# A change to a kernel

A Trainium2 kernel in Tile for eight cores. Each change is traced through the code before it is run; then its result is given, and at the end why.

## The inputs

From the reference program:

~~~python
D_MODEL = 2048
BATCH = 1
SEQ = 256
DEPTH = 1
EPS = 1e-6
N_BRANCH = 3
BRANCH_WIDTH = D_MODEL // 4
SGU_GROUPS = 8
SGU_GROUP_DIM = BRANCH_WIDTH // SGU_GROUPS
SGU_CHUNK = 128
MOBA_HEADS = 8
MOBA_HEAD_DIM = BRANCH_WIDTH // MOBA_HEADS
MOBA_BLOCK = 256
MOBA_TOPK = 3
MOBA_QBLOCK = 64
POOL_WINDOWS = (2, 4, 8, 16)
POOL_GROUPS = 4
POOL_GROUP_DIM = BRANCH_WIDTH // POOL_GROUPS
IN_SPLIT_POINTS = tuple(BRANCH_WIDTH * i for i in range(1, 7))
IN_WIDTH = 6 * BRANCH_WIDTH + N_BRANCH * D_MODEL
D_FF = 11 * D_MODEL // 4
CONV_WIDTH = 3
N_MOD = 6
kernel_name = "hybrid_sgu_moba_pool_block"
_first_inputs = setup_float32
_narrow_inputs = setup_float32
~~~

The reference program's inputs, by name, type and shape, before any split over the cores:

~~~text
x: bfloat16 [1, 256, 2048]
c: bfloat16 [1, 2048]
g_pre_mix: bfloat16 [1, 2048]
g_post_mix: bfloat16 [1, 2048]
g_pre_ffn: bfloat16 [1, 2048]
g_post_ffn: bfloat16 [1, 2048]
w_ada: bfloat16 [1, 2048, 12288]
b_ada: bfloat16 [1, 12288]
w_in: bfloat16 [1, 2048, 9216]
b_in: bfloat16 [1, 9216]
sgu_norm_g: bfloat16 [1, 512]
sgu_w: bfloat16 [1, 8, 128, 128]
sgu_b: bfloat16 [1, 8, 128]
pool_w: bfloat16 [1, 4, 128, 128]
pool_scale: bfloat16 [1, 512]
w_sgu_out: bfloat16 [1, 512, 2048]
w_moba_out: bfloat16 [1, 512, 2048]
w_pool_out: bfloat16 [1, 512, 2048]
w_out: bfloat16 [1, 2048, 2048]
w_up: bfloat16 [1, 2048, 11264]
w_conv: bfloat16 [1, 3, 11264]
b_conv: bfloat16 [1, 11264]
w_down: bfloat16 [1, 5632, 2048]
~~~

## The kernel

This version passes the check below.

~~~python
import ml_dtypes
import numpy as np
import concourse.bass as bass
from concourse import mybir
F32 = mybir.dt.float32
BF = mybir.dt.bfloat16
ACT = mybir.ActivationFunctionType
ALU = mybir.AluOpType
AX = mybir.AxisListType
EPS = 1e-6
ALL = ("core_a", "core_b", "hbm")
GROUPS = [list(range(8))]
def input_shard_spec():
    return {
        "w_sgu_out": (None, None, ALL),
        "w_moba_out": (None, None, ALL),
        "w_pool_out": (None, None, ALL),
        "w_out": (None, ALL, None),
        "w_down": (None, ALL, None),
        "sgu_w": (None, ALL, None, None),
        "sgu_b": (None, ALL, None),
        "sgu_norm_g": (None, ALL),
    }
def _const_tables():
    i = np.arange(128)
    ident = np.eye(128, dtype=np.float32)
    keep = (i[:, None] <= i[None, :]).astype(np.float32)
    k = np.arange(256)
    rel = k[None, :] - (128 + i[:, None])
    dist = np.where(rel <= 0, rel, -1e30).astype(np.float32)
    core = np.zeros((8, 128, 385), np.float32)
    for c in range(8):
        w = (2, 4, 8, 16)[c // 2]
        a = np.zeros((256, 256), np.float32)
        for tt in range(256):
            lo = max(tt + 1 - w, 0)
            a[lo : tt + 1, tt] = 1.0 / min(tt + 1, w)
        a -= np.eye(256, dtype=np.float32)
        core[c, :, 0:128] = a[0:128, 0:128]
        core[c, :, 128:256] = a[0:128, 128:256]
        core[c, :, 256:384] = a[128:256, 128:256]
        core[c, :, 384] = 2.0 ** -(c + 1)
    bf = ml_dtypes.bfloat16
    return ident.astype(bf), np.concatenate([keep, dist], axis=1).astype(bf), core.reshape(1024, 385).astype(bf)
def kernel(tc, ins, outs):
    nc = tc.nc
    V, S, G, T = nc.vector, nc.scalar, nc.gpsimd, nc.tensor
    ident_np, mask_np, core_np = _const_tables()
    ident_t = nc.inline_tensor(ident_np, name="own_ident_tbl")
    mask_t = nc.inline_tensor(mask_np, name="own_mask_tbl")
    core_t = nc.inline_tensor(core_np, name="own_core_tbl")
    x = ins["x"][0]
    w_ada, w_in, w_up, w_down = ins["w_ada"][0], ins["w_in"][0], ins["w_up"][0], ins["w_down"][0]
    b_in, b_ada = ins["b_in"][0], ins["b_ada"][0]
    with (
        tc.sbuf_pool(name="sb", bufs=1) as sb,
        tc.sbuf_pool(name="wk", bufs=2) as wk,
        tc.sbuf_pool(name="wr", bufs=6) as wr,
        tc.sbuf_pool(name="wf", bufs=6) as wf,
        tc.sbuf_pool(name="wc", bufs=6) as wc,
        tc.psum_pool(name="ps", bufs=8) as pp,
    ):
        def bank(shape, dt=F32, name="bank"):
            return pp.tile(shape, dt, name=name, tag="bank")
        chain = []
        def load(out, in_, window=1150000):
            d = nc.sync.dma_start(out=out, in_=in_)
            size = 2 * int(np.prod(out.shape))
            i, total = len(chain), size
            while i and total + chain[i - 1][1] <= window:
                i -= 1
                total += chain[i][1]
            if i:
                tc.add_manual_dep(
                    d.ins, chain[i - 1][0].ins.name,
                    mybir.DependencyInfo(mybir.DependencyClass.Sync, mybir.DependencyReason.DATA),
                    reason="few loads in flight",
                )
            chain.append((d, size))
            return d
        bigA = sb.tile([128, 4096], BF, name="bigA")
        bigB = sb.tile([128, 4096], BF, name="bigB")
        xg = bigA[:].rearrange("p (r f) -> p r f", r=8)
        rs = [bigA[:, 2048 * h : 2048 * h + 2048].rearrange("p (r f) -> p r f", r=8) for h in range(2)]
        y_r = [
            [bigB[:, 512 * (4 * h + b) : 512 * (4 * h + b) + 512].rearrange("p (i f) -> p i f", i=4) for b in range(3)]
            for h in range(2)
        ]
        h2g = [bigB[:, 2048 * h : 2048 * h + 2048].rearrange("p (r f) -> p r f", r=8) for h in range(2)]
        og = h2g
        modg1 = sb.tile([128, 8, 4], F32, name="modg1")
        modg2a = sb.tile([128, 8, 2], F32, name="modg2a")
        modg2b = sb.tile([128, 8, 4], F32, name="modg2b")
        modg3 = sb.tile([128, 8, 2], F32, name="modg3")
        st_r = [sb.tile([128, 8, 6], F32, name=f"st_r{h}") for h in range(2)]
        pr_r = [sb.tile([128, 8, 64], BF, name=f"pr_r{h}") for h in range(2)]
        outs_sh = [bigA, bigB, modg1, modg2a, modg2b, modg3, *st_r, *pr_r]
        wa1 = [wr.tile([128, 8, 256], BF, name=f"wa1_{i}", tag="ring") for i in range(4)]
        wb = [sb.tile([128, 8, 384], BF, name=f"wb{i}", tag=f"wb{i}") for i in range(2)]
        wgt = [[sb.tile([128, 8, 256], BF, name=f"wgt{b}{kk}", tag=f"big{2 * b + kk}") for kk in range(2)] for b in range(3)]
        wbr = [sb.tile([128, 4, 256], BF, name=f"wbr{b}") for b in range(2)]
        wpo = sb.tile([128, 4, 256], BF, name="wpo")
        wou = sb.tile([128, 2, 2048], BF, name="wou", tag="wou")
        hT = sb.tile([128, 16, 256], BF, name="hT", tag="hT")
        xo = sb.tile([128, 512], BF, name="xo")
        xres = [sb.tile([128, 256], BF, name=f"xres{h}") for h in range(2)]
        idt = sb.tile([128, 128], BF, name="idt")
        msk = sb.tile([128, 384], BF, name="msk")
        cort = sb.tile([128, 385], BF, name="cort")
        rows1 = sb.tile([128, 128], BF, name="rows1")
        rows2 = sb.tile([8, 704], BF, name="rows2")
        rows3 = sb.tile([9, 256], BF, name="rows3")
        sgw = sb.tile([128, 128], BF, name="sgw")
        plw = sb.tile([128, 4, 128], BF, name="plw")
        brow = sb.tile([1, 384], BF, name="brow")
        gbc = sb.tile([128, 64], BF, name="gbc")
        gp8 = sb.tile([8, 2, 256], BF, name="gp8")
        ident = idt[:]
        keep = msk[:, 0:128]
        dist = msk[:, 128:384]
        with tc.collective(replica_groups=GROUPS, shared_outs=[t[:] for t in outs_sh], sems=24) as cc, tc.manual_schedule():
            sem_i = [0]
            def send(pieces, dst, **pat):
                sem = cc.sems[sem_i[0]]
                sem_i[0] += 1
                total = 0
                for o, i in pieces:
                    total += cc.remote_dma_broadcast_einops(o, i, remote_sem=sem, **pat)
                cc.wait_inc(sem, total, acquire=[dst])
            def rows_of(ap):
                return ap.rearrange("(r p) -> r p", p=128)
            V.memset(rows1[:], 0.0)
            mhalf = sb.tile([128, 1], F32, name="mhalf")
            V.memset(mhalf[:], -0.5)
            ones = sb.tile([1, 128], BF, name="ones")
            V.memset(ones[:], 1.0)
            S.dma_start(out=rows1[0:16, :], in_=rows_of(ins["c"][0]))
            S.dma_start(out=rows1[16:32, :], in_=rows_of(ins["g_pre_mix"][0]))
            S.dma_start(out=rows1[32:36, :], in_=rows_of(ins["pool_scale"][0]))
            S.dma_start(out=rows1[36:37, :], in_=ins["sgu_b"][0])
            S.dma_start(out=rows1[40:56, :], in_=rows_of(ins["g_pre_ffn"][0]))
            nc.sync.dma_start(out=idt[:], in_=ident_t[:, :])
            load(wpo[:], ins["w_pool_out"][0].rearrange("(g p) n -> p g n", p=128))
            for b, nm in enumerate(("w_sgu_out", "w_moba_out")):
                load(wbr[b][:], ins[nm][0].rearrange("(p i) n -> p i n", i=4))
            pid_sp = nc.sync.partition_id()
            nc.sync.dma_start(
                out=xo[:], in_=x[bass.ds(pid_sp * 32, 32), :].rearrange("t (q f) -> (t q) f", q=4)
            )
            def load_k(t, w, kk, col, n):
                for j in range(2):
                    r0 = 1024 * kk + 512 * j
                    load(
                        t[:, 4 * j : 4 * j + 4, :],
                        w[r0 : r0 + 512, bass.ds(pid_sp * n + col, n)].rearrange("(k p) n -> p k n", p=128),
                    )
            for kk in range(2):
                for m in range(2):
                    load_k(wa1[2 * kk + m], w_ada, kk, 2048 * m, 256)
            for kk in range(2):
                load_k(wb[kk], w_in, kk, 0, 384)
            for b in range(3):
                for kk in range(2):
                    load_k(wgt[b][kk], w_in, kk, 3072 + 2048 * b, 256)
            for n in range(2):
                for k in range(2):
                    load(
                        wou[:, k, 1024 * n : 1024 * n + 1024],
                        ins["w_out"][0, 128 * k : 128 * k + 128, 1024 * n : 1024 * n + 1024],
                    )
            wa2 = []
            for m in (2, 4, 3):
                for kk in range(2):
                    t = wr.tile([128, 8, 256], BF, name=f"wa2_{m}{kk}", tag="ring")
                    load_k(t, w_ada, kk, 2048 * m, 256)
                    wa2.append(t)
            def load_ffn():
                tags = {"A2": "wb0", "B2": "wb1", "A3": "hT", "B3": "wou"}
                for i in range(4):
                    for half, nm in ((0, "A"), (1, "B")):
                        key = f"{nm}{i}"
                        wu[key] = sb.tile([128, 4, 768 - 64 * half], BF, name="wu" + key, tag=tags.get(key, "wu" + key))
                    for j in range(2):
                        for half, nm in ((0, "A"), (1, "B")):
                            r0 = 512 * i + 256 * j
                            load(
                                wu[f"{nm}{i}"][:, 2 * j : 2 * j + 2, 0:704],
                                w_up[r0 : r0 + 256, bass.ds(pid_sp * 704 + 5632 * half, 704)].rearrange(
                                    "(k p) n -> p k n", p=128
                                ),
                            )
                for i in range(6):
                    wd.append(sb.tile([128, 2048], BF, name=f"wd{i}", tag=f"big{i}"))
                load(wd[5][64:128, :], w_down[640:704, :])
                for i in range(5):
                    for n in range(2):
                        s = slice(1024 * n, 1024 * n + 1024)
                        load(wd[i][:, s], w_down[128 * i : 128 * i + 128, s])
                for kk in range(2):
                    t = wr.tile([128, 8, 256], BF, name=f"wa3_{kk}", tag="ring")
                    load_k(t, w_ada, kk, 2048 * 5, 256)
                    wa3.append(t)
            wu, wd, wa3 = {}, [], []
            pid_g = nc.gpsimd.partition_id()
            G.dma_start(out=rows3[0:6, :], in_=b_ada.rearrange("(m n) -> m n", m=6)[:, bass.ds(pid_g * 256, 256)])
            G.dma_start(
                out=rows3[6:9, :], in_=b_in[3072:9216].rearrange("(m n) -> m n", m=3)[:, bass.ds(pid_g * 256, 256)]
            )
            pid_v = nc.vector.partition_id()
            grp = sb.tile([128, 48], F32, name="grp")
            V.tensor_reduce(grp[:, 0:16], ident.rearrange("p (t q) -> p t q", q=8), AX.X, ALU.add)
            V.tensor_reduce(grp[:, 16:48], ident.rearrange("p (t q) -> p t q", q=4), AX.X, ALU.add)
            blk = sb.tile([128, 16, 8], F32, name="blk")
            blk4 = sb.tile([128, 32, 4], F32, name="blk4")
            V.tensor_scalar(
                blk4[:], grp[:, 16:48].rearrange("p (t o) -> p t o", o=1).broadcast_to([128, 32, 4]), 1.0 / 2048.0, None, ALU.mult
            )
            V.tensor_scalar(
                blk[:], grp[:, 0:16].rearrange("p (t o) -> p t o", o=1).broadcast_to([128, 16, 8]), 1.0 / 2048.0, None, ALU.mult
            )
            perm = sb.tile([128, 128], BF, name="perm")
            V.tensor_copy(perm[:].rearrange("p (t q) -> p t q", q=8), ident.rearrange("p (q t) -> p t q", q=8))
            sel = sb.tile([8, 16, 8], BF, name="sel")
            V.tensor_copy(sel[:], idt[0:8, 0:8].rearrange("p (o q) -> p o q", o=1).broadcast_to([8, 16, 8]))
            def rstd_of(var_ap, name):
                ve = wk.tile([128, 1], F32, name="ve", tag="ve_" + name)
                V.tensor_scalar(ve[:], var_ap, EPS, None, ALU.add)
                r = wk.tile([128, 1], F32, name=name, tag=name)
                G.tensor_tensor(r[:], ve[:], mhalf[:], ALU.pow)
                return r
            def token_rstd(src, name, block, width):
                junk = wk.tile([128, width], BF, name="jk", tag="jk")
                s = wk.tile([128, 1], F32, name="s", tag="s_" + name)
                S.activation(junk[:], src, ACT.Square, accum_out=s[:])
                pm = bank([128, 1])
                T.matmul(pm[:], block, s[:], start=True, stop=True)
                return rstd_of(pm[:], name)
            r = token_rstd(xo[:], "rx", blk4[:].rearrange("p t q -> p (t q)"), 512)
            xn = sb.tile([128, 512], BF, name="xn")
            V.tensor_scalar(xn[:], xo[:], r[:, 0:1], None, ALU.mult)
            px = bank([128, 4, 128], BF)
            for i in range(4):
                T.transpose(px[:, i, :], xn[:, 128 * i : 128 * i + 128], ident)
            xs = sb.tile([128, 512], BF, name="xs")
            V.tensor_copy(
                xs[:].rearrange("p (q i t) -> p q i t", q=4, i=4), px[:].rearrange("p i (t q) -> p q i t", q=4)
            )
            send([(xg, xs[:])], xg, repeat="R p f -> S p R f")
            tp = bank([128, 128], BF)
            T.transpose(tp[:], rows1[:], ident)
            vec = sb.tile([128, 56], F32, name="vec")
            V.tensor_copy(vec[:], tp[:, 0:56])
            gpre, psc, sgb, gpre2 = vec[:, 16:32], vec[:, 32:36], vec[:, 36:37], vec[:, 40:56]
            th = sb.tile([128, 16], F32, name="th")
            S.activation(th[:], vec[:, 0:16], ACT.Tanh, scale=0.5)
            cnd = sb.tile([128, 16], F32, name="cnd")
            V.scalar_tensor_tensor(cnd[:], th[:], 1.0, vec[:, 0:16], ALU.add, ALU.mult)
            cond = sb.tile([128, 16], BF, name="cond")
            V.tensor_scalar(cond[:], cnd[:], 0.5, None, ALU.mult)
            t3 = bank([128, 2, 10], BF)
            for e in range(2):
                T.transpose(t3[:, e, 0:9], rows3[:, 128 * e : 128 * e + 128], idt[0:9, 0:9])
            vec3 = sb.tile([128, 9, 2], F32, name="vec3")
            V.tensor_copy(vec3[:].rearrange("p m e -> p e m"), t3[:, :, 0:9])
            bgh = sb.tile([128, 6], F32, name="bgh")
            V.tensor_scalar(bgh[:], vec3[:, 6:9, :].rearrange("p m e -> p (m e)"), 0.5, None, ALU.mult)
            pb = [sb.tile([128, 22, 64], BF, name=f"pb{h}") for h in range(2)]
            G.dma_start(out=brow[:], in_=b_in[bass.ds(pid_g * 384, 384)].rearrange("(o n) -> o n", o=1))
            G.dma_start(out=cort[:], in_=core_t[bass.ds(pid_g * 128, 128), :])
            G.dma_start(out=gbc[:], in_=ins["sgu_norm_g"][0].rearrange("(o n) -> o n", o=1).broadcast_to([128, 64]))
            for h in range(2):
                G.memset(pb[h][:], 0.0)
            def gemv(parts, dst):
                pm = bank([128, 2 * len(parts)])
                last = (1, len(parts) - 1, 1, 7)
                for kk in range(2):
                    for i, (tiles, m) in enumerate(parts):
                        for e in range(2):
                            for k in range(8):
                                T.matmul(
                                    pm[:, 2 * i + e : 2 * i + e + 1],
                                    tiles[kk][:, k, 128 * e : 128 * e + 128],
                                    cond[:, 8 * kk + k : 8 * kk + k + 1],
                                    start=(kk, i, e, k) == (0, 0, 0, 0),
                                    stop=(kk, i, e, k) == last,
                                )
                for i, (tiles, m) in enumerate(parts):
                    V.tensor_tensor(dst[:, 2 * i : 2 * i + 2], pm[:, 2 * i : 2 * i + 2], vec3[:, m, :], ALU.add)
            ml1 = sb.tile([128, 4], F32, name="ml1")
            gemv([((wa1[0], wa1[2]), 0), ((wa1[1], wa1[3]), 1)], ml1)
            send([(modg1[:], ml1[:])], modg1[:], repeat="R p f -> S p R f")
            for n in range(3):
                G.dma_start(
                    out=(msk, sgw, plw)[n][:],
                    in_=(mask_t[:, :], ins["sgu_w"][0, 0], ins["pool_w"][0].rearrange("g (p r) d -> (g p) r d", r=4))[n],
                )
            for n in range(2):
                G.dma_start(out=gp8[:, n, :], in_=ins[("g_post_mix", "g_post_ffn")[n]][0].rearrange("(q f) -> q f", q=8))
            for h in range(2):
                G.dma_start(
                    out=xres[h][:], in_=x[bass.ds(pid_g * 16 + 128 * h, 16), :].rearrange("t (q f) -> (t q) f", q=8)
                )
            G.dma_start(
                out=rows2[0:6, :],
                in_=ins["w_conv"][0].rearrange("v (a n) -> (v a) n", a=2)[:, bass.ds(pid_g * 704, 704)],
            )
            G.dma_start(
                out=rows2[6:8, :], in_=ins["b_conv"][0].rearrange("(a n) -> a n", a=2)[:, bass.ds(pid_g * 704, 704)]
            )
            warm = bank([128, 256])
            for n in range(40):
                T.matmul(warm[:], ident, xs[:, 0:256], start=True, stop=True)
            a1 = sb.tile([128, 8, 2], F32, name="a1")
            V.scalar_tensor_tensor(
                a1[:], modg1[:, :, 2:4], 1.0, gpre.rearrange("p (r e) -> p r e", e=2), ALU.add, ALU.mult
            )
            for j in range(16):
                o = hT[:, j, :].rearrange("p (r t) -> p r t", r=8)
                i = xg[:, :, 32 * j : 32 * j + 32]
                sc, sh = a1[:, j // 2, j % 2 : j % 2 + 1], modg1[:, j // 2, j % 2 : j % 2 + 1]
                if j % 3 == 1:
                    S.activation(o, i, ACT.Identity, bias=sh, scale=sc)
                else:
                    V.tensor_scalar(o, i, sc, sh, ALU.mult, ALU.add)
            sec = [sb.tile([128, 6, 64], BF, name=f"sec{h}") for h in range(2)]
            qT = sb.tile([64, 256], BF, name="qT")
            kT = sb.tile([64, 256], BF, name="kT")
            gu_g = [sb.tile([128, 64], F32, name=f"gug{h}") for h in range(2)]
            gu_b = [sb.tile([128, 64], F32, name=f"gub{h}") for h in range(2)]
            gvv = [sb.tile([128, 2, 64], F32, name=f"gvv{h}") for h in range(2)]
            rot = (pid_v * 6) % 8
            def project(h):
                tok = slice(128 * h, 128 * h + 128)
                pt = bank([128, 384])
                for k in range(16):
                    T.matmul(pt[:], hT[:, k, tok], wb[k // 8][:, k % 8, :], start=k == 0, stop=False)
                T.matmul(pt[:], ones[:], brow[:], start=False, stop=True)
                p6 = pt[:].rearrange("p (s n) -> p s n", n=64)
                V.tensor_copy(pb[h][:, bass.ds(rot + 8, 6), :], p6)
                V.tensor_copy(pb[h][:, bass.ds(rot, 6), :], p6)
                send(
                    [(pr_r[h][:], pb[h][:, 8:16, :].rearrange("p s f -> p (s f)"))], pr_r[h][:],
                    rearrange="R p (S f) -> S p R f",
                )
            def sections(h):
                for s in (1, 0, 2, 3, 5, 4):
                    V.tensor_copy(sec[h][:, s, :], pr_r[h][:, bass.ds((pid_v + 8 * s) // 6, 1), :].rearrange("p o f -> p (o f)"))
                    if s == 1:
                        S.activation(gvv[h][:, 1, :], sec[h][:, 1, :], ACT.Gelu_apprx_tanh)
                    if s == 0:
                        S.activation(gvv[h][:, 0, :], sec[h][:, 0, :], ACT.Gelu_apprx_tanh)
            def sgu_stats(h):
                st = sb.tile([128, 6], F32, name=f"st{h}")
                V.bn_stats(st[:], gvv[h][:, 1, :])
                send([(st_r[h][:], st[:])], st_r[h][:], repeat="R p f -> S p R f")
            def sgu_gates(h):
                V.tensor_tensor(gu_g[h][:], gvv[h][:, 0, :], gbc[:], ALU.mult)
                V.tensor_scalar(gu_b[h][:], gvv[h][:, 0, :], sgb, None, ALU.mult)
            def share_y(h, b, src):
                send([(y_r[h][b], src)], y_r[h][b], repeat="R (p i) f -> S (R p) i f", sizes={"i": 4, "p": 16})
            def qk(h):
                tok = slice(128 * h, 128 * h + 128)
                pq = bank([128, 128], BF)
                T.transpose(pq[:], sec[h][:, 2:4, :].rearrange("p s n -> p (s n)"), ident)
                V.tensor_scalar(qT[:, tok], pq[0:64, :], 0.125, None, ALU.mult)
                V.tensor_copy(kT[:, tok], pq[64:128, :])
            def pool_branch(h):
                po = bank([64, 128])
                if h == 0:
                    T.matmul(po[:], sec[0][:, 5, :], cort[:, 0:128], start=True, stop=True)
                else:
                    T.matmul(po[:], sec[0][:, 5, :], cort[:, 128:256], start=True, stop=False)
                    T.matmul(po[:], sec[1][:, 5, :], cort[:, 256:384], start=False, stop=True)
                yp = sb.tile([64, 128], BF, name=f"yp{h}")
                V.tensor_copy(yp[:], po[:])
                share_y(h, 2, yp[:])
            def moba_scores(h):
                n = 128 * (h + 1)
                sc = bank([128, 256])
                T.matmul(sc[:, 0:n], qT[:, 128 * h : 128 * h + 128], kT[:, 0:n], start=True, stop=True)
                lg = wf.tile([128, 256], F32, name="lg", tag="f1k")
                V.scalar_tensor_tensor(lg[:, 0:n], dist[:, 256 - n : 256], slope[:, 0:1], sc[:, 0:n], ALU.mult, ALU.add)
                mx = wk.tile([128, 1], F32, name="mx", tag="mx")
                V.tensor_reduce(mx[:], lg[:, 0:n], AX.X, ALU.max, negate=True)
                ex = wf.tile([128, 256], F32, name="ex", tag="f1k")
                sm = wk.tile([128, 1], F32, name="sm", tag="sm")
                S.activation(ex[:, 0:n], lg[:, 0:n], ACT.Exp, bias=mx[:, 0:1], accum_out=sm[:])
                return ex, sm
            def moba_probs(h, ex, sm):
                n = 128 * (h + 1)
                ri = wk.tile([128, 1], F32, name="ri", tag="ri")
                V.reciprocal(ri[:], sm[:])
                pr = wk.tile([128, 256], BF, name="pr", tag="pr")
                V.tensor_scalar(pr[:, 0:n], ex[:, 0:n], ri[:, 0:1], None, ALU.mult)
                ptp = bank([128, 2, 128], BF)
                for a in range(h + 1):
                    T.transpose(ptp[:, a, :], pr[:, 128 * a : 128 * a + 128], ident)
                pT = wk.tile([128, 2, 128], BF, name="pT", tag="pT")
                V.tensor_copy(pT[:, 0 : h + 1, :], ptp[:, 0 : h + 1, :])
                return pT
            def moba_values(h, pT):
                ov = bank([64, 128])
                for a in range(h + 1):
                    T.matmul(ov[:], sec[a][:, 4, :], pT[:, a, :], start=a == 0, stop=a == h)
                ym = sb.tile([64, 128], BF, name=f"ym{h}")
                V.tensor_copy(ym[:], ov[:])
                share_y(h, 1, ym[:])
            def sgu_norm(h):
                mv = wk.tile([128, 2], F32, name="mv", tag="mv")
                V.bn_aggr(mv[:], st_r[h][:].rearrange("p r f -> p (r f)"))
                r = rstd_of(mv[:, 1:2], "rv")
                vn = wk.tile([128, 64], BF, name="vn", tag="vn")
                V.tensor_scalar(vn[:], gvv[h][:, 1, :], mv[:, 0:1], r[:, 0:1], ALU.subtract, ALU.mult)
                return vn
            def sgu_mix(h, vn):
                mx = bank([128, 64])
                T.matmul(mx[:], sgT[:], vn[:], start=True, stop=True)
                y1 = wk.tile([128, 64], F32, name="y1", tag="y1")
                V.tensor_tensor(y1[:], mx[:], gu_g[h][:], ALU.mult)
                y2 = wk.tile([128, 64], BF, name="y2", tag="y2")
                V.tensor_tensor(y2[:], y1[:], gu_b[h][:], ALU.add)
                return y2
            def sgu_send(h, y2):
                yt = bank([64, 128], BF)
                T.transpose(yt[:], y2[:], ident)
                ys = sb.tile([64, 128], BF, name=f"ys{h}")
                V.tensor_copy(ys[:], yt[:])
                share_y(h, 0, ys[:])
            gt = [sb.tile([128, 2, 256], BF, name=f"gt{b}") for b in range(3)]
            def gate(b, c, h0=0, nh=2):
                tok = slice(128 * h0, 128 * (h0 + nh))
                pg = bank([128, 128 * nh])
                for k in range(16):
                    T.matmul(
                        pg[:], wgt[b][k // 8][:, k % 8, 128 * c : 128 * c + 128], hT[:, k, tok], start=k == 0, stop=k == 15
                    )
                S.activation(gt[b][:, c, tok], pg[:], ACT.Tanh, bias=bgh[:, 2 * b + c : 2 * b + c + 1], scale=0.5)
            plT = sb.tile([128, 4, 128], BF, name="plT")
            wpp = sb.tile([128, 4, 256], BF, name="wpp")
            sgT = sb.tile([128, 128], BF, name="sgT")
            slope = sb.tile([128, 1], F32, name="slope")
            def sgu_weights():
                tq = bank([128, 128], BF)
                T.transpose(tq[:], sgw[:], ident)
                V.tensor_tensor(sgT[:], tq[:], keep, ALU.mult)
            def pool_transposes():
                tl = bank([128, 4, 128], BF)
                for i in range(4):
                    T.transpose(tl[:, i, :], plw[:, i, :], ident)
                V.tensor_copy(plT[:], tl[:])
                for g in range(4):
                    G.tensor_scalar(wpo[:, g, :], wpo[:, g, :], psc[:, g : g + 1], None, ALU.mult)
            def pool_weights():
                for i2 in range(2):
                    pw = bank([128, 2, 256])
                    for i in range(2):
                        for g in range(4):
                            T.matmul(
                                pw[32 * g : 32 * g + 32, i, :],
                                plT[:, 2 * i2 + i, 32 * g : 32 * g + 32],
                                wpo[:, g, :],
                                start=True,
                                stop=True,
                                tile_position=(0, 32 * g),
                            )
                    S.copy(wpp[:, 2 * i2 : 2 * i2 + 2, :], pw[:])
            def merge(h):
                tok = slice(128 * h, 128 * h + 128)
                parts = []
                for b, w in enumerate((wbr[0], wbr[1], wpp)):
                    pb_ = bank([128, 2, 128])
                    for c in range(2):
                        for i in range(4):
                            T.matmul(
                                pb_[:, c, :], w[:, i, 128 * c : 128 * c + 128], y_r[h][b][:, i, :], start=i == 0, stop=i == 3
                            )
                    t = wf.tile([128, 2, 128], F32, name=f"mg{b}", tag="f1k")
                    V.scalar_tensor_tensor(t[:], gt[b][:, :, tok], 1.0, pb_[:], ALU.add, ALU.mult)
                    parts.append(t)
                V.tensor_tensor(parts[0][:], parts[0][:], parts[1][:], ALU.add)
                mg = wk.tile([128, 2, 128], BF, name="mg", tag="mg")
                V.tensor_tensor(mg[:], parts[0][:], parts[2][:], ALU.add)
                return mg
            def partial_out(h, lhs, rhs, nk, scale, between=()):
                sbp = wk.tile([128, 2048], BF, name="sbp", tag="sbp")
                sem = cc.sems[sem_i[0]]
                sem_i[0] += 1
                total = 0
                for n in range(4):
                    po = bank([128, 512])
                    for k in range(nk):
                        T.matmul(po[:], lhs(k), rhs(k, n), start=k == 0, stop=k == nk - 1)
                    o = sbp[:, 512 * n : 512 * n + 512]
                    if n % 2:
                        V.tensor_scalar(o, po[:], scale, None, ALU.mult)
                    else:
                        S.activation(o, po[:], ACT.Copy, scale=scale)
                    total += cc.remote_dma_broadcast_einops(
                        rs[h][32 * n : 32 * n + 32], o, remote_sem=sem,
                        rearrange="R (S t) (q f) -> S (q t) R f", sizes={"t": 16, "q": 2},
                    )
                    if n < len(between):
                        between[n]()
                cc.wait_inc(sem, total, acquire=[rs[h]])
            def w_out_half(h, mg):
                partial_out(h, lambda k: mg[:, k, :], lambda k, n: wou[:, k, 512 * n : 512 * n + 512], 2, 0.5)
            def spread(src, name):
                mb = wk.tile([128, 2, 16, 8], BF, name="mb", tag="mb")
                pb_ = bank([128, 2, 128])
                for e in range(2):
                    V.tensor_copy(mb[:, e], src[:, :, e].rearrange("p (o r) -> p o r", o=1).broadcast_to([128, 16, 8]))
                    T.matmul(pb_[:, e, :], mb[:, e].rearrange("p t r -> p (t r)"), ident, start=True, stop=True)
                return pb_[:].rearrange("p e d -> p (e d)")
            gpb = [sb.tile([128, 256], F32, name=f"gpb{i}") for i in range(2)]
            gg1, gg2 = gpb
            ml2a = sb.tile([128, 2], F32, name="ml2a")
            ml2b = sb.tile([128, 4], F32, name="ml2b")
            ml3 = sb.tile([128, 2], F32, name="ml3")
            cw = sb.tile([128, 44], F32, name="cw")
            def small_tables():
                for i in range(2):
                    pb_ = bank([128, 256])
                    T.matmul(pb_[:], sel[:].rearrange("p t q -> p (t q)"), gp8[:, i, :], start=True, stop=True)
                    S.copy(gpb[i][:], pb_[:])
                tw = bank([128, 6, 8], BF)
                for i in range(5):
                    T.transpose(tw[:, i, :], rows2[:, 128 * i : 128 * i + 128], idt[0:8, 0:8])
                T.transpose(tw[0:64, 5, :], rows2[:, 640:704], idt[0:8, 0:8])
                cw3 = cw[:].rearrange("p (v i) -> p v i", i=11)
                for a in range(2):
                    V.tensor_copy(cw3[:, :, 6 * a : 6 * a + 5], tw[:, 0:5, a::2].rearrange("p i v -> p v i"))
                    V.tensor_copy(cw3[64 * a : 64 * a + 64, :, 5], tw[0:64, 5, a::2])
            def reduced(r):
                py = bank([128, 256])
                for k in range(8):
                    T.matmul(py[:], perm[:], r[:, k, :], start=k == 0, stop=k == 7)
                return py
            blk_ = blk[:].rearrange("p t q -> p (t q)")
            x2 = [sb.tile([128, 256], F32, name=f"x2_{h}") for h in range(2)]
            def square_sum(src, name):
                junk = wk.tile([128, 256], BF, name="jk", tag="jk")
                s = wk.tile([128, 1], F32, name="s", tag="s_" + name)
                S.activation(junk[:], src, ACT.Square, accum_out=s[:])
                return s
            def token_mean(s, name):
                pm = bank([128, 1])
                T.matmul(pm[:], blk_, s[:], start=True, stop=True)
                return rstd_of(pm[:], name)
            def middle(h):
                py = reduced(rs[h])
                s = square_sum(py[:], "r1")
                yield
                r = token_mean(s, "r1")
                t = wf.tile([128, 256], F32, name="t1", tag="f1k")
                V.scalar_tensor_tensor(t[:], py[:], r[:, 0:1], gg1[:], ALU.mult, ALU.mult)
                V.tensor_tensor(x2[h][:], t[:], xres[h][:], ALU.add)
                s = square_sum(x2[h][:], "r2")
                yield
                r = token_mean(s, "r2")
                hb = wk.tile([128, 256], BF, name="hb", tag="hb")
                V.tensor_scalar(hb[:], x2[h][:], r[:, 0:1], None, ALU.mult)
                yield
                pt = bank([128, 2, 128], BF)
                for e in range(2):
                    T.transpose(pt[:, e, :], hb[:, 128 * e : 128 * e + 128], ident)
                hs = sb.tile([128, 256], BF, name=f"hs{h}")
                V.tensor_copy(
                    hs[:].rearrange("p (e q t) -> p e q t", e=2, q=8), pt[:].rearrange("p e (t q) -> p e q t", q=8)
                )
                send([(h2g[h], hs[:])], h2g[h], repeat="R p f -> S p R f")
                yield
            a2 = sb.tile([128, 8, 2], F32, name="a2")
            h2T = sb.tile([128, 16, 256], BF, name="h2T")
            def modulate(h):
                for k in range(16):
                    q, e = k // 2, k % 2
                    o = h2T[:, k, 128 * h : 128 * h + 128].rearrange("p (r t) -> p r t", r=8)
                    i = h2g[h][:, :, 128 * e + 16 * q : 128 * e + 16 * q + 16]
                    sc, sh = a2[:, q, e : e + 1], modg2b[:, q, 2 + e : 3 + e]
                    if k % 3 == 1:
                        S.activation(o, i, ACT.Identity, bias=sh, scale=sc)
                    else:
                        V.tensor_scalar(o, i, sc, sh, ALU.mult, ALU.add)
            actT = sb.tile([128, 6, 256], BF, name="actT")
            zs = [sb.tile([128, 258], BF, name=f"zs{i}") for i in range(11)]
            for i in range(11):
                G.memset(zs[i][:, 0:2], 0.0)
            pz = []
            order = (5, 0, 6, 1, 7, 2, 8, 3, 9, 4, 10)
            slot = {t: i for i, t in enumerate(order)}
            def tails(i):
                for j in range(2):
                    G.tensor_copy(wu[f"A{i}"][:, 2 * j : 2 * j + 2, 704:768], wu[f"B{i}"][:, 2 * j : 2 * j + 2, 640:704])
            def up(h, i, tiles=order, js=(0, 1)):
                wl, wr_ = wu[f"A{i}"], wu[f"B{i}"]
                tok = slice(128 * h, 128 * h + 128)
                for t in tiles:
                    s = slot[t]
                    o = pz[h][s // 4][:, s % 4, :]
                    for kk in [2 * j + d for j in js for d in range(2)]:
                        k = 4 * i + kk
                        w = wl[:, kk, 128 * t : 128 * t + 128] if t < 6 else wr_[:, kk, 128 * t - 768 : 128 * t - 640]
                        T.matmul(
                            o, w, h2T[:, k, tok], start=k == 0 and s % 4 == 0, stop=k == 15 and s in (3, 7, 10)
                        )
            def conv(h, i):
                c0 = 128 * h
                p = pz[h][slot[i] // 4][:, slot[i] % 4, :]
                S.copy(zs[i][:, 2 + c0 : 130 + c0], p)
                acc = wc.tile([128, 128], F32, name="acc", tag="acc")
                S.activation(acc[:], p, ACT.Identity, bias=cw[:, 33 + i : 34 + i], scale=cw[:, 22 + i : 23 + i])
                V.scalar_tensor_tensor(
                    acc[:], zs[i][:, 1 + c0 : 129 + c0], cw[:, 11 + i : 12 + i], acc[:], ALU.mult, ALU.add
                )
                V.scalar_tensor_tensor(acc[:], zs[i][:, c0 : 128 + c0], cw[:, i : i + 1], acc[:], ALU.mult, ALU.add)
                return acc
            def glu(h, i, ga, va):
                tok = slice(128 * h, 128 * h + 128)
                gl = wk.tile([128, 128], F32, name="gl", tag="gl")
                if i == 5:
                    S.activation(gl[64:128, :], ga[0:64, :], ACT.Gelu_apprx_tanh)
                    G.tensor_tensor(actT[64:128, 5, tok], gl[64:128, :], ga[64:128, :], ALU.mult)
                else:
                    S.activation(gl[:], ga[:], ACT.Gelu_apprx_tanh)
                    G.tensor_tensor(actT[:, i, tok], gl[:], va[:], ALU.mult)
            def finish_up(h, chunks):
                acc, ready = {}, []
                for t in order:
                    for c in chunks:
                        up(h, c, (t,))
                    if slot[t] in (3, 7, 10):
                        for u in order[slot[t] // 4 * 4 : slot[t] + 1]:
                            acc[u] = conv(h, u)
                            while ready:
                                glu(h, *ready.pop())
                            if u == 5:
                                ready.append((5, acc[5], None))
                            elif u > 5:
                                ready.append((u - 6, acc[u - 6], acc[u]))
                while ready:
                    glu(h, *ready.pop())
            load_ffn()
            project(0)
            V.tensor_copy(slope[:], cort[:, 384:385])
            project(1)
            gate(0, 0, 0, 1)
            sections(0)
            sgu_stats(0)
            gate(0, 1, 0, 1)
            qk(0)
            pool_branch(0)
            sections(1)
            sgu_stats(1)
            sgu_gates(0)
            sgu_gates(1)
            gate(1, 0, 0, 1)
            ex0 = moba_scores(0)
            qk(1)
            pool_branch(1)
            sgu_weights()
            gate(1, 1, 0, 1)
            ex1 = moba_scores(1)
            vn0 = sgu_norm(0)
            pT0 = moba_probs(0, *ex0)
            gate(2, 0, 0, 1)
            y20 = sgu_mix(0, vn0)
            vn1 = sgu_norm(1)
            moba_values(0, pT0)
            pool_transposes()
            gate(2, 1, 0, 1)
            sgu_send(0, y20)
            pT1 = moba_probs(1, *ex1)
            y21 = sgu_mix(1, vn1)
            pool_weights()
            moba_values(1, pT1)
            sgu_send(1, y21)
            gate(0, 0, 1, 1)
            mg0 = merge(0)
            gate(0, 1, 1, 1)
            gate(1, 0, 1, 1)
            w_out_half(0, mg0)
            small_tables()
            gate(1, 1, 1, 1)
            gemv([((wa2[0], wa2[1]), 2)], ml2a)
            send([(modg2a[:], ml2a[:])], modg2a[:], repeat="R p f -> S p R f")
            gate(2, 0, 1, 1)
            mid0 = middle(0)
            next(mid0)
            gate(2, 1, 1, 1)
            V.tensor_tensor(gg1[:], spread(modg2a, "g1"), gg1[:], ALU.mult)
            next(mid0)
            mg1 = merge(1)
            next(mid0)
            w_out_half(1, mg1)
            next(mid0)
            gemv([((wa2[2], wa2[3]), 4), ((wa2[4], wa2[5]), 3)], ml2b)
            send([(modg2b[:], ml2b[:])], modg2b[:], repeat="R p f -> S p R f")
            V.scalar_tensor_tensor(
                a2[:], modg2b[:, :, 0:2], 1.0, gpre2.rearrange("p (r e) -> p r e", e=2), ALU.add, ALU.mult
            )
            modulate(0)
            tails(0)
            pz.append([bank([128, 4, 128]) for _ in range(3)])
            up(0, 0, js=(0,))
            mid1 = middle(1)
            next(mid1)
            up(0, 0, js=(1,))
            next(mid1)
            tails(1)
            up(0, 1, js=(0,))
            next(mid1)
            up(0, 1, js=(1,))
            next(mid1)
            modulate(1)
            tails(2)
            tails(3)
            up(0, 2)
            pz.append([bank([128, 4, 128]) for _ in range(3)])
            up(1, 0)
            finish_up(0, (3,))
            up(1, 1)
            finish_up(1, (2, 3))
            def down(h, between=()):
                tok = slice(128 * h, 128 * h + 128)
                def lhs(k):
                    return actT[64:128, 5, tok] if k == 0 else actT[:, k - 1, tok]
                def rhs(k, n):
                    s = slice(512 * n, 512 * n + 512)
                    return wd[5][64:128, s] if k == 0 else wd[k - 1][:, s]
                partial_out(h, lhs, rhs, 6, 1.0, between)
            def finish(h):
                py = reduced(rs[h])
                s = square_sum(py[:], "r3")
                yield
                r = token_mean(s, "r3")
                t = wf.tile([128, 256], F32, name="t3", tag="f1k")
                V.scalar_tensor_tensor(t[:], py[:], r[:, 0:1], gg2[:], ALU.mult, ALU.mult)
                ob = wk.tile([128, 256], BF, name="ob", tag="ob")
                V.tensor_tensor(ob[:], t[:], x2[h][:], ALU.add)
                send([(og[h], ob[:])], og[h], repeat="R p f -> S p R f")
                nc.sync.dma_start(
                    out=outs[0][0, 128 * h : 128 * h + 128, :].rearrange("(r t) (q f) -> (t q) r f", t=16, q=8), in_=og[h]
                )
                yield
            def mod3():
                gemv([((wa3[0], wa3[1]), 5)], ml3)
                send([(modg3[:], ml3[:])], modg3[:], repeat="R p f -> S p R f")
            down(0, (lambda: None, mod3))
            V.tensor_tensor(gg2[:], spread(modg3, "g2"), gg2[:], ALU.mult)
            fin0, fin1 = finish(0), finish(1)
            down(1, (lambda: None, lambda: next(fin0), lambda: next(fin0)))
            next(fin1)
            next(fin1)
~~~

## The check

Each version is built for the chip and then run in the instruction-level simulator with its race detector on. The run must end, and the outputs must be finite and agree with the reference within bounds. A version can fail by a data race, a semaphore race, a deadlock, NaN or inf, wrong values, a read of memory that it has not written, or a refusal by the build. The simulator fills memory that was never written with NaN and refuses most reads of bytes that still belong to an earlier tile. Tile gives a tile its slot at its first write; tiles of one tag take their slots in the order in which the code first writes them, while other ready work may be reordered; a deadlock over slots is found when the kernel is built.

## Change 1, to the kernel above

~~~diff
--- before.py
+++ after.py
@@ -134,16 +134,14 @@
             V.memset(mhalf[:], -0.5)
             ones = sb.tile([1, 128], BF, name="ones")
             V.memset(ones[:], 1.0)
+            pid_sp = nc.sync.partition_id()
+            S.dma_start(out=idt[:], in_=ident_t[:, :])
             S.dma_start(out=rows1[0:16, :], in_=rows_of(ins["c"][0]))
+            S.dma_start(out=wpo[:], in_=ins["w_pool_out"][0].rearrange("(g p) n -> p g n", p=128))
             S.dma_start(out=rows1[16:32, :], in_=rows_of(ins["g_pre_mix"][0]))
-            S.dma_start(out=rows1[32:36, :], in_=rows_of(ins["pool_scale"][0]))
-            S.dma_start(out=rows1[36:37, :], in_=ins["sgu_b"][0])
-            S.dma_start(out=rows1[40:56, :], in_=rows_of(ins["g_pre_ffn"][0]))
-            nc.sync.dma_start(out=idt[:], in_=ident_t[:, :])
-            load(wpo[:], ins["w_pool_out"][0].rearrange("(g p) n -> p g n", p=128))
-            for b, nm in enumerate(("w_sgu_out", "w_moba_out")):
-                load(wbr[b][:], ins[nm][0].rearrange("(p i) n -> p i n", i=4))
-            pid_sp = nc.sync.partition_id()
+            S.dma_start(out=wbr[0][:], in_=ins["w_sgu_out"][0].rearrange("(p i) n -> p i n", i=4))
+            G.dma_start(out=rows1[32:36, :], in_=rows_of(ins["pool_scale"][0]))
+            G.dma_start(out=rows1[36:37, :], in_=ins["sgu_b"][0])
             nc.sync.dma_start(
                 out=xo[:], in_=x[bass.ds(pid_sp * 32, 32), :].rearrange("t (q f) -> (t q) f", q=4)
             )
@@ -162,6 +160,7 @@
             for b in range(3):
                 for kk in range(2):
                     load_k(wgt[b][kk], w_in, kk, 3072 + 2048 * b, 256)
+            load(wbr[1][:], ins["w_moba_out"][0].rearrange("(p i) n -> p i n", i=4))
             for n in range(2):
                 for k in range(2):
                     load(
@@ -206,6 +205,7 @@
             G.dma_start(
                 out=rows3[6:9, :], in_=b_in[3072:9216].rearrange("(m n) -> m n", m=3)[:, bass.ds(pid_g * 256, 256)]
             )
+            G.dma_start(out=rows1[40:56, :], in_=rows_of(ins["g_pre_ffn"][0]))
             pid_v = nc.vector.partition_id()
             grp = sb.tile([128, 48], F32, name="grp")
             V.tensor_reduce(grp[:, 0:16], ident.rearrange("p (t q) -> p t q", q=8), AX.X, ALU.add)
@@ -264,12 +264,19 @@
             V.tensor_copy(vec3[:].rearrange("p m e -> p e m"), t3[:, :, 0:9])
             bgh = sb.tile([128, 6], F32, name="bgh")
             V.tensor_scalar(bgh[:], vec3[:, 6:9, :].rearrange("p m e -> p (m e)"), 0.5, None, ALU.mult)
+            for g in range(4):
+                S.activation(wpo[:, g, :], wpo[:, g, :], ACT.Copy, scale=psc[:, g : g + 1])
             pb = [sb.tile([128, 22, 64], BF, name=f"pb{h}") for h in range(2)]
             G.dma_start(out=brow[:], in_=b_in[bass.ds(pid_g * 384, 384)].rearrange("(o n) -> o n", o=1))
             G.dma_start(out=cort[:], in_=core_t[bass.ds(pid_g * 128, 128), :])
             G.dma_start(out=gbc[:], in_=ins["sgu_norm_g"][0].rearrange("(o n) -> o n", o=1).broadcast_to([128, 64]))
             for h in range(2):
                 G.memset(pb[h][:], 0.0)
+            def warm_up(n):
+                warm = bank([128, 256])
+                for _ in range(n):
+                    T.matmul(warm[:], ident, xs[:, 0:256], start=True, stop=True)
+            warm_up(10)
             def gemv(parts, dst):
                 pm = bank([128, 2 * len(parts)])
                 last = (1, len(parts) - 1, 1, 7)
@@ -307,9 +314,7 @@
             G.dma_start(
                 out=rows2[6:8, :], in_=ins["b_conv"][0].rearrange("(a n) -> a n", a=2)[:, bass.ds(pid_g * 704, 704)]
             )
-            warm = bank([128, 256])
-            for n in range(40):
-                T.matmul(warm[:], ident, xs[:, 0:256], start=True, stop=True)
+            warm_up(22)
             a1 = sb.tile([128, 8, 2], F32, name="a1")
             V.scalar_tensor_tensor(
                 a1[:], modg1[:, :, 2:4], 1.0, gpre.rearrange("p (r e) -> p r e", e=2), ALU.add, ALU.mult
@@ -448,8 +453,6 @@
                 for i in range(4):
                     T.transpose(tl[:, i, :], plw[:, i, :], ident)
                 V.tensor_copy(plT[:], tl[:])
-                for g in range(4):
-                    G.tensor_scalar(wpo[:, g, :], wpo[:, g, :], psc[:, g : g + 1], None, ALU.mult)
             def pool_weights():
                 for i2 in range(2):
                     pw = bank([128, 2, 256])
@@ -502,8 +505,8 @@
                     if n < len(between):
                         between[n]()
                 cc.wait_inc(sem, total, acquire=[rs[h]])
-            def w_out_half(h, mg):
-                partial_out(h, lambda k: mg[:, k, :], lambda k, n: wou[:, k, 512 * n : 512 * n + 512], 2, 0.5)
+            def w_out_half(h, mg, between=()):
+                partial_out(h, lambda k: mg[:, k, :], lambda k, n: wou[:, k, 512 * n : 512 * n + 512], 2, 0.5, between)
             def spread(src, name):
                 mb = wk.tile([128, 2, 16, 8], BF, name="mb", tag="mb")
                 pb_ = bank([128, 2, 128])
@@ -582,6 +585,7 @@
                     else:
                         V.tensor_scalar(o, i, sc, sh, ALU.mult, ALU.add)
             actT = sb.tile([128, 6, 256], BF, name="actT")
+            G.memset(actT[0:64, 5, :], 0.0)
             zs = [sb.tile([128, 258], BF, name=f"zs{i}") for i in range(11)]
             for i in range(11):
                 G.memset(zs[i][:, 0:2], 0.0)
@@ -676,33 +680,32 @@
             sgu_send(1, y21)
             gate(0, 0, 1, 1)
             mg0 = merge(0)
-            gate(0, 1, 1, 1)
-            gate(1, 0, 1, 1)
-            w_out_half(0, mg0)
-            small_tables()
-            gate(1, 1, 1, 1)
             gemv([((wa2[0], wa2[1]), 2)], ml2a)
             send([(modg2a[:], ml2a[:])], modg2a[:], repeat="R p f -> S p R f")
+            gate(0, 1, 1, 1)
+            w_out_half(0, mg0)
+            gemv([((wa2[2], wa2[3]), 4), ((wa2[4], wa2[5]), 3)], ml2b)
+            send([(modg2b[:], ml2b[:])], modg2b[:], repeat="R p f -> S p R f")
+            small_tables()
+            gate(1, 0, 1, 1)
+            V.tensor_tensor(gg1[:], spread(modg2a, "g1"), gg1[:], ALU.mult)
+            gate(1, 1, 1, 1)
+            mid0, mid1 = middle(0), middle(1)
+            next(mid0)
             gate(2, 0, 1, 1)
-            mid0 = middle(0)
             next(mid0)
             gate(2, 1, 1, 1)
-            V.tensor_tensor(gg1[:], spread(modg2a, "g1"), gg1[:], ALU.mult)
-            next(mid0)
             mg1 = merge(1)
             next(mid0)
-            w_out_half(1, mg1)
-            next(mid0)
-            gemv([((wa2[2], wa2[3]), 4), ((wa2[4], wa2[5]), 3)], ml2b)
-            send([(modg2b[:], ml2b[:])], modg2b[:], repeat="R p f -> S p R f")
+            w_out_half(1, mg1, (lambda: None, lambda: next(mid0)))
             V.scalar_tensor_tensor(
                 a2[:], modg2b[:, :, 0:2], 1.0, gpre2.rearrange("p (r e) -> p r e", e=2), ALU.add, ALU.mult
             )
+            G.memset(wd[5][0:64, :].bitcast(F32), 0.0)
             modulate(0)
             tails(0)
             pz.append([bank([128, 4, 128]) for _ in range(3)])
             up(0, 0, js=(0,))
-            mid1 = middle(1)
             next(mid1)
             up(0, 0, js=(1,))
             next(mid1)
@@ -723,10 +726,9 @@
             def down(h, between=()):
                 tok = slice(128 * h, 128 * h + 128)
                 def lhs(k):
-                    return actT[64:128, 5, tok] if k == 0 else actT[:, k - 1, tok]
+                    return actT[:, k, tok]
                 def rhs(k, n):
-                    s = slice(512 * n, 512 * n + 512)
-                    return wd[5][64:128, s] if k == 0 else wd[k - 1][:, s]
+                    return wd[k][:, 512 * n : 512 * n + 512]
                 partial_out(h, lhs, rhs, 6, 1.0, between)
             def finish(h):
                 py = reduced(rs[h])
@@ -737,6 +739,7 @@
                 V.scalar_tensor_tensor(t[:], py[:], r[:, 0:1], gg2[:], ALU.mult, ALU.mult)
                 ob = wk.tile([128, 256], BF, name="ob", tag="ob")
                 V.tensor_tensor(ob[:], t[:], x2[h][:], ALU.add)
+                yield
                 send([(og[h], ob[:])], og[h], repeat="R p f -> S p R f")
                 nc.sync.dma_start(
                     out=outs[0][0, 128 * h : 128 * h + 128, :].rearrange("(r t) (q f) -> (t q) r f", t=16, q=8), in_=og[h]
@@ -749,5 +752,7 @@
             V.tensor_tensor(gg2[:], spread(modg3, "g2"), gg2[:], ALU.mult)
             fin0, fin1 = finish(0), finish(1)
             down(1, (lambda: None, lambda: next(fin0), lambda: next(fin0)))
-            next(fin1)
-            next(fin1)
+            next(fin0)
+            warm_up(8)
+            for _ in range(3):
+                next(fin1)
~~~

### Trace

1. The diff, hunk by hunk.
 - Head: `idt`, `wpo` and `wbr[0]` move to the ScalarE DMA queue. Two `rows1` pieces move to GpSimd. `pid_sp` is computed earlier.
 - `wbr[1]` loads after the `wgt` tiles. `rows1[40:56]` loads on GpSimd after `rows3`.
 - The scaling of `wpo` moves from GpSimd to ScalarE and becomes `ACT.Copy` with `scale=psc[:, g:g+1]`.
 - The 40 warm matmuls become 10 and 22, plus 8 near the end, each call taking one tile of tag "bank".
 - `w_out_half` takes `between`.
 - New memsets: `actT[0:64, 5, :]` and `wd[5][0:64, :].bitcast(F32)`.
 - The middle is reordered: both gemvs on `wa2`, their sends, `small_tables`, `gg1`, `mid0`.
 - `down` uses six full 128-row steps.
 - `finish` gains a yield, and the tail calls change.

2. Head loads. Who writes `rows1` before `T.transpose(tp[:], rows1[:], ident)`? `V.memset(rows1[:], 0.0)` comes first, then rows 0:16 and 16:32 from ScalarE, and 32:36, 36:37 and 40:56 from GpSimd. All five come before the transpose in the text. Rows 37:40 and 56:128 stay zero. The pieces are disjoint, and each overlaps the memset, so each is a tracked write after write. `idt` is still written in full before the first `tensor_reduce` over `ident`. `pid_sp` precedes the `xo` load and `load_k`.

3. `load` chain. `wpo` and `wbr[0]` leave it, so the first entry is a `wa1` piece. A piece of [128,4,256] counts 262144 bytes, so four make 1048576 and a fifth would exceed 1150000. The fifth load therefore waits on the first. The `wbr[1]` load has 262144 bytes as well. Every dependency points backwards in one queue, so the chain has no cycle.

4. `S.activation(wpo[:, g, :], wpo[:, g, :], ACT.Copy, scale=psc[:, g : g + 1])`. Is a pointer scale legal here? The Trainium skill on ScalarE activation tables says that scale and bias may be immediates or per-partition SBUF pointers whichever table is read, though it also notes special operand handling for Copy in the back end without detailing it. `psc` is `vec[:, 32:36]`, fp32 in SBUF, written by `V.tensor_copy(vec[:], tp[:, 0:56])` earlier in the text. Input and output are the same bf16 elements in SBUF. Is the scale applied exactly once? The GpSimd loop in `pool_transposes` is removed, and `pool_weights` reads `wpo` later, so yes. A small doubt about the operand form remains.

5. Warm matmuls. `xs` has no later writer and is written before `warm_up(10)`. Each warm tile is written only by PE and is never held for a reader, so its bank frees once the matmuls end. With 8 banks no later tile waits on an unreachable release.

6. `between` and the generators. `middle` yields four times. Calls for `mid0`: one after `gate(1,1,1,1)`, one after `gate(2,0,1,1)`, one after `merge(1)`, and the fourth inside `w_out_half(1, ...)` after n=1. `mid1` is created early, but its body does not run until its first `next`, so nothing is allocated out of place; it also gets four calls. `finish` now yields three times. `fin0` gets two in `down(1)` and one after it; `fin1` gets three in the loop. None runs past its last yield, and both output halves are sent and stored.

7. Semaphores. Uses: xg 1, modg1 2, projects 4, stats 6, six y shares 12, w_out 14, modg2a and modg2b 16, h2g 18, down 20, modg3 21, og 23. That is within 24. In the nested case, `partial_out(1)` takes its own index before `next(mid0)` takes the following one, and `sem` is local, so totals do not mix. Could a nested wait block forever? The h2g[0] wait needs each peer's h2g[0] send, and that needs rs[0], whose four sends all precede it in the text. No core's h2g[0] send needs the n=2 or n=3 pieces of rs[1].

8. Shared buffers. h2g[0] is `bigB[:, 0:2048]`, over y_r[0]. Can a fast peer overwrite it while a core still reads y_r[0] in `merge(0)`? The peer sends h2g[0] only after `reduced(rs[0])`, and rs[0] carries every core's partial computed from its own `merge(0)`. That closes it. y_r[1] starts at column 2048 and is disjoint. `modg2a` and `modg2b` have no earlier use, so earlier sends overwrite nothing. og[0] waits for all `down(0)` partials, which follow `modulate(0)` and `up`. The later send of og[0] only delays it.

9. Gemvs moved up. Is `wa2` loaded by then without a cycle? The ring has 6 slots: wa1 takes 4 and wa2[0], wa2[1] take the other two. wa2[2..5] take the wa1 slots, released by the first gemv. All these loads precede `load_ffn` in the queue. wa3 needs slots of wa2[0] and wa2[1], freed earlier than before.

10. `gg1`. `small_tables()` writes `gpb[0]` before `spread(modg2a, "g1")` multiplies it. The reader is the second stage of `mid0`, which comes after. The product has a single PSUM operand. For half 1 all six gates come before `merge(1)`: (0,0), (0,1), (1,0), (1,1), (2,0), (2,1). PSUM: `py` of `mid0` is held across one gate, within 8 banks.

11. `wd[5]` memset. The tile has tag big5, the slot of `wgt[2][1]`, last read by `gate(2, 1, 1, 1)`. Its first writer is the sync load of rows 64:128; the memset covers rows 0:64 on GpSimd. What orders the memset behind the gate's reads, apart from slot handling? The third stage of `mid0` runs the `token_mean` matmul on PE after that gate, VectorE reads it in `ve`, and GpSimd's `pow` reads `ve`; the memset follows in the GpSimd queue. The Trainium skill on TensorE says that MATMULs start and complete in program order, so the `wgt` reads are finished. The bytes are released on that path too.

12. Could that memset hang GpSimd? At worst it waits for the wd[5] load. That load stands behind A2/B2 (wb, projects), A3 (hT, gates) and B3 (wou, matmuls of `w_out_half(1)`). None of these needs a GpSimd instruction after the memset; `tails(0)` and the pow of `mid1` come later. No cycle. The bitcast view is [64, 1024] fp32, 4096 bytes per row, whole words.

13. `down`. For k=5, `lhs` reads all 128 partitions of `actT[:, 5, tok]`. Rows 0:64 are zero from the early memset, and `glu` for i=5 writes only rows 64:128. `rhs` reads `wd[5]`: rows 0:64 zero, 64:128 = `w_down[640:704]`. Zero times zero adds nothing and no NaN remains. For k=0..4, `actT` chunk k meets `wd[k]`, the former k-1 pairing. `start` at k=0 and `stop` at k=5 form one group per bank.

14. Tail. `ob` is written in stage two and read in stage three; pool wk has two slots, one per half. `wk` tile `hb` is likewise held across `merge(1)` results, with two slots and one user until `mid1`. No tile size grows.

15. Weighing. No fault was found. The riskiest new access is the GpSimd memset of `wd[5][0:64, :]` over the old `wgt[2][1]` slot, closed by the PE, VectorE and GpSimd path through `G.tensor_tensor(r[:], ve[:], mhalf[:], ALU.pow)` of `mid0`'s third stage. The residual doubts are the Copy activation with a pointer scale and unseen builder rules on the collective. The forecast is that the version passes.

Verdict before the run: it passes the check (chance of passing: 86 in 100).

### Result

The version passed the check.

## Why change 1 passed

A near version deadlocked:

~~~text
concourse.bass_interp.DeadlockException: Deadlock detected!
Tile wd5_497 (needed by I-498, InstMemset from kernel.py::193) is waiting for a slot of tag 'big5' of pool 'sb' (bufs=1); all of that tag's slots are held by wgt21_133.
Tile wuA3_486 (needed by I-488, InstDMACopy from kernel.py::67) is waiting for a slot of tag 'hT' of pool 'sb' (bufs=1); all of that tag's slots are held by hT_138.
If the tiles on a line above must be live at the same time, raise bufs= for their tag or give some of them another tag.
Core 0, ins I-489, InstDMACopy from kernel.py::67 deadlocked waiting for instruction I-488, InstDMACopy from kernel.py::67 to start in instruction I-489
[cut]
~~~

From that version to this one:

~~~diff
--- before.py
+++ after.py
@@ -191,5 +191,4 @@
                 for i in range(6):
                     wd.append(sb.tile([128, 2048], BF, name=f"wd{i}", tag=f"big{i}"))
-                V.memset(wd[5][0:64, :].bitcast(F32), 0.0)
                 load(wd[5][64:128, :], w_down[640:704, :])
                 for i in range(5):
@@ -703,4 +702,5 @@
                 a2[:], modg2b[:, :, 0:2], 1.0, gpre2.rearrange("p (r e) -> p r e", e=2), ALU.add, ALU.mult
             )
+            G.memset(wd[5][0:64, :].bitcast(F32), 0.0)
             modulate(0)
             tails(0)
~~~

The likeliest place to break was the zeroing of `wd[5][0:64, :]`. Its tag `big5` has one slot, held by `wgt[2][1]` until `gate(2, 1, 1, 1)` has read it.

The near version put `V.memset(wd[5][0:64, :].bitcast(F32), 0.0)` inside `load_ffn()`, which the code calls before `project(0)`. The message names it: wd5, needed by an InstMemset, waits for `big5` held by `wgt21_133`. VectorE then stands at that memset. Behind it are the copies of `project` and `sections`, which `qk` needs. The later gates, up to `gate(2, 1, 1, 1)`, stand behind `qk` in the TensorE queue, so the release never comes. The same block explains `wuA3`: tag `hT` is held because those gates also read `hT`.

In this version the first write of `wd[5]` is `load(wd[5][64:128, :], w_down[640:704, :])`, on the sync queue, where only further loads stand behind it until the final output. `G.memset(wd[5][0:64, :].bitcast(F32), 0.0)` comes after the last gate and after `w_out_half(1, ...)`. No instruction that frees `big5`, `hT` or `wou` lies behind it on GpSimd.

The deciding rule comes from the task's statement on slots at first write and from the message: under `tc.manual_schedule()`, where each engine issues its instructions in the order written, an instruction waiting for a slot must not stand ahead, on its engine, of work that the slot's release needs.

The trace in hindsight. The forecast was right. Step 12 decided it, by following the wd[5] load behind A2/B2, A3 and B3 and finding no GpSimd instruction after the memset among their needs; step 11 named the old holder.

Step 14 is false in "`hb` is likewise held across `merge(1)` results": `hb` is written in the third stage, called after `merge(1)`, and read in the fourth, inside `w_out_half(1, ...)`. It is held across that call's first two chunks. The verdict does not depend on it.

The pass settles, for build and simulator, the Copy activation with a pointer scale (step 4) and the doubt in step 15 about unseen builder rules on the collective. A run on a chip is not run.

To carry over. When, under `tc.manual_schedule()`, an early fill is added to a tile that reuses a one-slot tag, find where its first write stands in its engine's queue, and check that nothing behind it there is needed to finish the old tile's last reads.
